# A change to a kernel

A Trainium2 kernel in Tile for eight cores. Each change is traced through the code before it is run; then its result is given, and at the end why.

## The inputs

From the reference program:

~~~python
D_MODEL = 1024
BATCH = 1
SEQ = 2048
DEPTH = 2
N_MEM = 256
N_MIXERS = 2
N_A = (DEPTH + 1) // 2
N_B = DEPTH // 2
MIX_WIDTH = D_MODEL
MEM_HEADS = 4
MEM_HEAD_DIM = MIX_WIDTH // 4 // MEM_HEADS
MEM_WIDTH = MEM_HEADS * MEM_HEAD_DIM
MIXER_WIDTH = MIX_WIDTH - MEM_WIDTH
GLA_HEADS = 4
GLA_DV = MIXER_WIDTH // GLA_HEADS
GLA_DK = GLA_DV // 2
GLA_HK = GLA_HEADS * GLA_DK
GLA_GATE_RANK = 16
GLA_GATE_TAU = 16.0
GLA_CHUNK = 64
GLA_IN = 2 * GLA_HK + MIXER_WIDTH + GLA_GATE_RANK + MEM_WIDTH + MIX_WIDTH
DIL_GROUPS = ((128, 1), (512, 4), (2048, 16))
DIL_HEADS = 6
DIL_HEAD_DIM = MIXER_WIDTH // DIL_HEADS
DIL_IN = len(DIL_GROUPS) * 3 * MIXER_WIDTH + MEM_WIDTH + MIX_WIDTH
ROPE_THETA = 500000.0
ROPE_DIM = DIL_HEAD_DIM // 4
NORM_EPS = 1e-6
kernel_name = "hybrid_gla_dilated_memxattn"
_drawn_inputs = setup_float32
def setup_float32(seed: int = 0) -> dict:
    key = jax.random.key(0)
    ks = jax.random.split(key, 16)
    f32 = jnp.float32
    nrm = lambda k, shape, scale: jax.random.normal(k, shape, f32) * scale
    return {
        "x": nrm(ks[0], (BATCH, SEQ, D_MODEL), 1.0),
        "mem": nrm(ks[1], (BATCH, N_MEM, D_MODEL), 1.0),
        "mem_norm_w": 1.0 + nrm(ks[2], (D_MODEL,), 0.02),
        "norm_w": 1.0 + nrm(ks[3], (DEPTH, D_MODEL), 0.02),
        "w_memkv": nrm(ks[4], (DEPTH, D_MODEL, 2 * MEM_WIDTH), D_MODEL ** -0.5),
        "w_out": nrm(ks[5], (DEPTH, MIX_WIDTH, D_MODEL), MIX_WIDTH ** -0.5),
        "w_in_a": nrm(ks[6], (N_A, D_MODEL, GLA_IN), D_MODEL ** -0.5),
        "w_gate_up": nrm(ks[7], (N_A, GLA_GATE_RANK, GLA_HK), GLA_GATE_RANK ** -0.5),
        "b_gate": nrm(ks[8], (N_A, GLA_HK), 0.1),
        "gla_norm_w": 1.0 + nrm(ks[9], (N_A, GLA_DV), 0.02),
        "w_in_b": nrm(ks[10], (N_B, D_MODEL, DIL_IN), D_MODEL ** -0.5),
        "final_norm_w": 1.0 + nrm(ks[11], (D_MODEL,), 0.02),
    }
def setup_float32(seed=0):
    import zlib
    import numpy as np
    out = dict(_drawn_inputs(seed))
    spreads = {}
    factors = {'mem_norm_w': 8.0,
     'norm_w': 3.057,
     'b_gate': 2.872,
     'gla_norm_w': 5.984,
     'final_norm_w': 2.829}
    for name, (base, spread) in spreads.items():
        noise = np.random.default_rng([zlib.crc32(name.encode()), seed]).standard_normal(out[name].shape)
        drawn = base * np.exp(spread * noise) if base else spread * noise
        out[name] = __import__('jax').numpy.asarray(drawn.astype(out[name].dtype))
    for name, factor in factors.items():
        out[name] = (out[name] * factor).astype(out[name].dtype)
    return out
def setup_inputs():
    return {k: jnp.asarray(v).astype(jnp.bfloat16) for k, v in setup_float32(0).items()}
~~~

## The kernel

This version passes the check below. Parts that the changes do not touch are left out, as marked.

~~~python
import numpy as np
import ml_dtypes
import concourse.bass as bass
from concourse import mybir
from concourse.libnrt import CoreAddress, get_dma_mask_from_physical, logical_to_physical_core_id
F32 = mybir.dt.float32
BF = mybir.dt.bfloat16
HF = mybir.dt.float16
U16 = mybir.dt.uint16
I32 = mybir.dt.int32
ALU = mybir.AluOpType
ACTF = mybir.ActivationFunctionType
# ... lines 13 to 85 left out
def kernel(tc, ins, outs):
# ... lines 87 to 95 left out
    dsend = nc.dram_tensor("dsend", [512, 396], U16)
    down = nc.dram_tensor("down", [512, 396], U16)
    haloR = nc.dram_tensor("halor", [8, 128, 1536], HF)
# ... lines 99 to 101 left out
    with st:
        cp = st.enter_context(tc.sbuf_pool(name="cp", bufs=1))
        wp = st.enter_context(tc.sbuf_pool(name="wp", bufs=1))
        ap_ = st.enter_context(tc.sbuf_pool(name="ap", bufs=1))
        rp = st.enter_context(tc.sbuf_pool(name="rp", bufs=2))
        ps = st.enter_context(tc.psum_pool(name="ps", bufs=1))
        def big(elems, tag, dt=BF):
            t = ap_.tile([128, elems], BF, name="b_" + tag, tag=tag)
            return t[:] if dt == BF else t[:].bitcast(dt)
        def pst(tag, bufs):
            return ps.tile([128, 512], F32, name=tag, tag=tag, bufs=bufs)
        def mmp():
            return pst("mm", 3)
# ... lines 115 to 119 left out
        def mmt():
            turn[0] += 1
            return (mmp, sct, mmp, ot, mmp, sct)[turn[0] % 6]()
        def weave(main, fill):
            j = 0
            for i, f in enumerate(main):
                f()
                while j < (i + 1) * len(fill) // len(main):
                    fill[j]()
                    j += 1
        def pipe(units):
            n = len(units)
            def slot(i):
                def run():
                    for s_ in range(3):
                        if 0 <= i - s_ < n:
                            units[i - s_][s_]()
                return run
            return [slot(i) for i in range(n + 2)]
        def defer(chunks):
            out_ = []
            prev = None
            def step(f, g):
                def run():
                    if f:
                        f()
                    if g:
                        g()
                return run
            for f, g in chunks:
                out_.append(step(f, prev))
                prev = g
            if prev:
                out_.append(prev)
            return out_
        def trt(name="tr"):
            return ps.tile([128, 1024], HF, name=name, tag="tr", bufs=2)
        A1 = big(3840, "A1")
        def f32s():
            return rp.tile([128, 384], F32, name="f32s", tag="f32", bufs=4)
        def junk_of(w):
            return big(2048, "br")[:, 0:1024] if w else A1[:, 2816:3840]
        flip = [0]
        def evac(o, i, eng=None):
            if eng is None:
                flip[0] ^= 1
                eng = "v" if flip[0] else "s"
            if eng == "v":
                nc.vector.tensor_copy(o, i)
            else:
                nc.scalar.copy(o, i)
        def mm(o, lhsT, rhs, start, stop):
            nc.tensor.matmul(o, lhsT, rhs, start=start, stop=stop)
        nc.scalar.preload_act_table_set("natural_log_exp_and_others")
        V = nc.vector
        xs = ap_.tile([128, 2, 1024], BF, name="xs", tag="x")
        nc.sync.dma_start(out=xs[:, 0, :], in_=x[0, 0:128, :])
        CW = 128 * 4 + 512 + 8
        cst = cp.tile([128, CW], BF, name="cst")
        nc.scalar.dma_start(out=cst[:], in_=t_consts[:, :])
        nc.sync.dma_start(out=xs[:, 1, :], in_=x[0, 128:256, :])
        wgu = cp.tile([32, 384], BF, name="wgu")
        nc.scalar.dma_start(out=wgu[0:16, :], in_=ins["w_gate_up"][0])
        nc.scalar.dma_start(out=wgu[16:17, :], in_=ins["b_gate"][0:1, :])
        nwr = cp.tile([24, 128], BF, name="nwr")
# ... lines 185 to 192 left out
        ind = cst[:, 1024:1026]
        wa = wp.tile([128, 22656], BF, name="wa")
        wA = wa[:, :].rearrange("p (k c) -> p k c", k=8)
        wav = ins["w_in_a"][0].rearrange("(k p) c -> p k c", p=128)
        def ldA(a, b):
# ... lines 198 to 205 stand in the diff
        ms = ap_.tile([128, 2, 1024], BF, name="ms", tag="bT")
        nc.sync.dma_start(out=ms[:], in_=ins["mem"][0].rearrange("(b p) d -> p b d", p=128))
        nc.sync.dma_start(out=wkv, in_=ins["w_memkv"][0].rearrange("(k p) c -> p k c", p=128))
        ldA(1808, 2832)
        mk = cp.tile([128, 84], F32, name="mk")
        nc.sync.dma_start(out=mk[:], in_=t_mk[bass.ds(pid, 1), :, :].rearrange("a p f -> (a p) f"))
        mask0 = cp.tile([128, 256], BF, name="mask0")
        nc.sync.dma_start(out=mask0[:], in_=t_mask0[bass.ds(pid, 1)].rearrange("a p f -> (a p) f"))
        glw = cp.tile([128, 192], BF, name="glw")
# ... lines 215 to 221 left out
        def late_loads(after):
            V.tensor_copy(wo[0:1, 0, 0:1], after)
            V.tensor_copy(wx[0:1, :].rearrange("p (n c) -> p n c", c=1024)[:, 0:17:1, 0:1], after.unsqueeze(1).to_broadcast([1, 17, 1]))
            nc.sync.dma_start(out=wo[:], in_=ins["w_out"][0].rearrange("(k p) c -> p k c", p=128))
            nc.sync.dma_start(out=wqm, in_=wbv[:, :, 6912:7168])
            for pt in range(3):
                ld23(0, pt)
        mhalf = cp.tile([128, 8], F32, name="mhalf")
        nc.gpsimd.memset(mhalf[:], -0.5)
# ... lines 231 to 266 stand in the diff
                for kk in range(2):
                    k = kp * 2 + kk
                    for b in range(2):
                        mm(t[:, (kk * 2 + b) * 128:(kk * 2 + b + 1) * 128], src[:, b, k * 128:(k + 1) * 128], dgs[b][:], True, True)
                for kk in range(2):
                    put(kp * 2 + kk, t[:, kk * 256:(kk + 1) * 256])
        def scale_to(dst, src, col, eng):
            if eng:
                nc.scalar.activation(dst, src, ACTF.Copy, scale=col)
            else:
                V.tensor_scalar_mul(dst, src, col)
        HM = big(4608, "HM", HF)
        hT = HM[:, 0:2048].rearrange("p (k t) -> p k t", k=8)
        memT = HM[:, 2048:4096].rearrange("p (k t) -> p k t", k=8)
        norm_T(xs, lambda k, t: scale_to(hT[:, k, :], t, nw[:, 0, k:k + 1], k % 2), first=True)
        glp = mmt()
        for k in range(8):
            mm(glp[0:16, 0:256], wA[:, k, 1536:1552], hT[:, k, :], k == 0, k == 7)
        glT = ap_.tile([32, 256], HF, name="glT")
# ... lines 286 to 288 left out
        def cut(t_, o_, n_, pat, **kw):
            return t_[:, o_:o_ + n_].rearrange(pat, **kw)
        L = cut(A1, 0, 768, "p (a f) -> p a f", a=2).bitcast(HF)
        ecb = big(3072, "dg", F32).rearrange("p (a j f) -> p a j f", a=2, j=2)
        ec, enc = ecb[:, :, 0], ecb[:, :, 1]
        v = cut(A2, 0, 1536, "p (a f) -> p a f", a=2).bitcast(HF)
        qm = cut(A2, 1536, 1536, "p (a b f) -> p a b f", a=2, b=2)
        AT = cut(A2, 3072, 1024, "p (a h f) -> p a h f", a=2, h=4)
        def projA(b, c0, n):
            p = mmt()
            for k in range(8):
                mm(p[:, :n], hT[:, k, b * 128:(b + 1) * 128], wA[:, k, c0:c0 + n], k == 0, k == 7)
            return p
        for b in range(2):
            z = mmt()
            mm(z[:, :384], glT[0:17, b * 128:(b + 1) * 128], wgu[0:17, :], True, True)
            az = f32s()
            nc.scalar.activation(az[:], z[:, :384], ACTF.Abs)
            nc.scalar.activation(az[:], az[:], ACTF.Exp, scale=-1.0)
            nc.scalar.activation(az[:], az[:], ACTF.Ln, bias=1.0)
            nc.vector.scalar_tensor_tensor(out=L[:, b, :], in0=z[:, :384], scalar=0.0, in1=az[:], op0=ALU.min, op1=ALU.subtract)
        qkp = {}
# ... lines 311 to 316 stand in the diff
            nc.scalar.activation(enc[:, b, :], c[:, :384], ACTF.Exp, scale=-1.0)
        sm = mmt()
        for h in range(4):
            for t in range(2):
                o = (h * 2 + t) * 2
                mm(sm[0:96, o:o + 2], L[:, t, h * 96:(h + 1) * 96], ind, True, True)
        QF = big(3120, "QF")
        Fb = QF[0:96, 2048:2824]
        V.tensor_reduce(out=Fb[:, 768:776].bitcast(F32), in_=sm[0:96, :16].rearrange("p (h t) -> p h t", h=4), axis=AX.X, op=ALU.add)
        es = ap_.tile([96, 4, 2, 2], F32, name="es")
# ... lines 327 to 332 stand in the diff
                evac(v[:, b, j * 384:(j + 1) * 384], p[:, :384])
        dcf = ap_.tile([96, 4, 8], F32, name="dcf")
        V.tensor_mul(dcf[:, :, 0:2], es[:, :, :, 0], es[:, :, :, 1])
        V.tensor_mul(dcf[:, :, 2:3], es[:, :, 1, 0:1], es[:, :, 0, 1:2])
        V.tensor_mul(dcf[:, :, 3:4], dcf[:, :, 1:2], es[:, :, 0, 1:2])
        V.tensor_mul(dcf[:, :, 4:5], dcf[:, :, 0:1], es[:, :, 1, 0:1])
        pre1 = ap_.tile([96, 4, 192], F32, name="pre1", tag="q1")
        d0s = []
        for hp in range(2):
            d0, d1 = mmt(), mmt()
            for hq in range(2):
                h = hp * 2 + hq
                for t, d in ((0, d0), (1, d1)):
                    mm(d[0:96, hq * 192:(hq + 1) * 192], qm[:, t, 1, h * 96:(h + 1) * 96], v[:, t, h * 192:(h + 1) * 192], True, True)
            for hq in range(2):
                h = hp * 2 + hq
                s = slice(hq * 192, (hq + 1) * 192)
                tmp = f32s()[0:96, 0:192]
                nc.scalar.activation(tmp[:], d0[0:96, s], ACTF.Copy, scale=dcf[:, h, 3:4])
                V.scalar_tensor_tensor(out=Fb[:, h * 192:(h + 1) * 192], in0=d1[0:96, s], scalar=es[:, h, 1, 1:2], in1=tmp[:], op0=ALU.mult, op1=ALU.add)
            d0s.append(d0)
        for h in range(4):
            nc.scalar.activation(pre1[:, h, :], d0s[h // 2][0:96, (h % 2) * 192:(h % 2 + 1) * 192], ACTF.Copy, scale=dcf[:, h, 2:3])
        Fr = ap_.tile([96, 8, 776], BF, name="Fr", tag="Fr")
        with tc.collective(replica_groups=GROUPS, shared_outs=[Fr[:]], sems=1, stream="F") as cc:
# ... lines 358 to 366 stand in the diff
            for j in range(2):
                for h in range(4):
                    nc.tensor.transpose(t[0:96, (j * 4 + h) * 128:(j * 4 + h + 1) * 128], qm[:, b, j, h * 96:(h + 1) * 96], ident)
            evac(qT[:, b].rearrange("p a h f -> p (a h f)"), t[0:96, :])
        nc.gpsimd.memset(AT, 0.0)
        for b in range(2):
            a = mmt()
            for h in range(4):
                mm(a[:, h * 128:(h + 1) * 128], qT[:, b, 1, h, :], qT[:, b, 0, h, :], True, True)
            V.copy_predicated(AT[:, b], gmask.bitcast(U16).unsqueeze(1).to_broadcast([128, 4, 128]), a[:].rearrange("p (h f) -> p h f", h=4))
        norm_T(ms, lambda k, t: scale_to(memT[:, k, :], t, nw[:, 2, k:k + 1], k % 2))
        mkv = ap_.tile([128, 2, 128], HF, name="mkv")
        p = mmt()
        for mt in range(2):
            for k in range(8):
                mm(p[:, mt * 128:(mt + 1) * 128], memT[:, k, mt * 128:(mt + 1) * 128], wkv[:, k, :], k == 0, k == 7)
        V.tensor_copy(mkv[:].rearrange("p a f -> p (a f)"), p[:, 0:256])
        MKV = ap_.tile([128, 8, 256], HF, name="MKV")
        with tc.collective(replica_groups=GROUPS, shared_outs=[MKV[:]], sems=1, stream="M") as cc:
            (rs,) = cc.sems
# ... lines 387 to 397 stand in the diff
                    sp = sct()
                    for hp in range(2):
                        mm(sp[:, hp * 256:(hp + 1) * 256], qmT[64 * r:64 * r + 64, hp, b * 128:(b + 1) * 128],
                           mkT[64 * r:64 * r + 64, i, hp, :], True, True)
                    nm = rp.tile([128, 2], F32, name="nm", tag="nm", bufs=4)
# ... lines 403 to 412 stand in the diff
                    t = trt()
                    for hp in range(2):
                        for m in range(2):
# ... lines 416 to 423 stand in the diff
                    o = ot()
# ... lines 425 to 432 stand in the diff
        osb = ap_.tile([128, 2, 1024], BF, name="osb", tag="br")
        qmT = ap_.tile([128, 2, 256], HF, name="qmT", tag="qmT")
        def bil(a):
            return a.rearrange("p (b i l) -> p b i l", b=2, i=4)
        def hTp(k):
            return hT[:, k, :].rearrange("p (b l i) -> p b i l", b=2, i=4)
        def gateA(j, pin=False):
            p = mmp()
            for jj in range(2):
# ... lines 442 to 448 stand in the diff
        M_ = A1[0:96, 768:1216].bitcast(F32).rearrange("p (h j i) -> p h j i", j=7, h=4)
        V.tensor_tensor(out=M_, in0=mk[0:96, 0:56].rearrange("p (j i) -> p j i", j=7).unsqueeze(1).to_broadcast([96, 4, 7, 8]),
                        in1=LD.rearrange("p i h -> p h i").unsqueeze(2).to_broadcast([96, 4, 7, 8]), op=ALU.mult)
# ... lines 452 to 457 stand in the diff
            eng.tensor_tensor(out=dg[:, a:a + 7, :], in0=ident[0:96, 0:96].unsqueeze(1).to_broadcast([96, 7, 96]),
# ... lines 459 to 466 stand in the diff
            for j in range(7):
                mm(s[0:96, 0:192], dg[:, h * 7 + j, :], Fr[:, j, h * 192:(h + 1) * 192], j == 0, j == 6)
            nc.scalar.activation(Sq[:, 0, h, :], s[0:96, 0:192], ACTF.Copy, scale=es[:, h, 0, 0:1])
            V.scalar_tensor_tensor(out=Sq[:, 1, h, :], in0=s[0:96, 0:192], scalar=dcf[:, h, 4:5], in1=pre1[:, h, :], op0=ALU.mult, op1=ALU.add)
        p = mmt()
# ... lines 472 to 478 stand in the diff
            for hp in range(2):
                for mt in range(2):
                    o = ((i * 2 + hp) * 2 + mt) * 128
                    nc.tensor.transpose(t[:, o:o + 128], MKV[:, i * 4 + hp, mt * 128:(mt + 1) * 128], idh)
# ... lines 483 to 492 stand in the diff
                for j in range(2):
                    o_ = mmt()
                    for hq in range(2):
                        h = j * 2 + hq
# ... lines 497 to 511 stand in the diff
                    t = mmt()
                    for c, w, at, hq in ((0, 128, 0, 0), (128, 64, 0, 0), (192, 64, 64, 1), (256, 128, 0, 1)):
                        mm(t[at:at + w, (c // 128) * 128:(c // 128 + 1) * 128], osb[:, b, j * 384 + c:j * 384 + c + w], diags[b, j * 2 + hq][:], True, True)
# ... lines 515 to 524 stand in the diff
        outa = {}
        def outA(b, ks):
            for n in range(2):
                sl = slice(n * 512, (n + 1) * 512)
                if ks[0] == 0:
                    outa[b, n] = mmt() if b else mmp()
                    mm(outa[b, n][:], pm, xs[:, b, sl], True, False)
                p = outa[b, n]
                for k in ks:
                    mm(p[:], bT[:, k, b, :], wo[:, k, sl], False, k == 7)
# ... lines 535 to 550 stand in the diff
            nc.sync.dma_start(out=w1[:, pt], in_=wbv[:, :, pt * 768:(pt + 1) * 768])
        slots[3]()
        oB(1)()
        outA(0, range(6))
        slots[4]()
        slots[5]()
        om_gated(bT, GA)
        outA(0, (6, 7))
        outA(1, range(8))
        hK = ap_.tile([128, 8, 256], HF, name="hK")
        SP_ = big(6208, "Fr", HF)
        sendP = SP_[:, 0:4096].rearrange("p (i h k f) -> p i h k f", i=4, h=2, k=8)
        KV = big(4608, "HM", HF).rearrange("p (s f) -> p s f", s=3)
        def v1(t, j):
            def f():
                p = mmp()
                for k in range(8):
                    mm(p[:, :384], hK[:, k, t * 128:(t + 1) * 128], w1[:, 2, k, j * 384:(j + 1) * 384], k == 0, k == 7)
# ... lines 569 to 577 stand in the diff
                    k = e * 4 + kk
                    mm(t[:, kk * 128:(kk + 1) * 128], x1[:, b, k * 128:(k + 1) * 128], d[:], True, True)
                if e:
                    for kk in range(4):
                        k = e * 4 + kk
                        nc.scalar.activation(hK[:, k, b * 128:(b + 1) * 128], t[:, kk * 128:(kk + 1) * 128], ACTF.Copy, scale=nw[:, 1, k:k + 1])
                else:
# ... lines 585 to 593 stand in the diff
        nc.gpsimd.tensor_copy(sPv[:, :, 1], hKv)
        hP = wa[:, 18432:22528].bitcast(HF).rearrange("p (r f) -> p r f", r=8)
        with tc.collective(replica_groups=GROUPS, shared_outs=[hP], sems=1, stream="P") as cc:
            (rs,) = cc.sems
            inc = cc.remote_dma_broadcast_einops(hP, sendP.rearrange("p i h k f -> p (i h) (k f)"), remote_sem=rs, rearrange="R p S f -> S p R f")
            cc.wait_inc(rs, inc, acquire=[hP])
        RT = big(3072, "dg").bitcast(HF)
        r23 = RT[0:32, 0:2048].rearrange("p (o c f) -> p o c f", o=2, c=2)
        nc.sync.dma_start(out=r23, in_=t_r23[bass.ds(pid, 1)].rearrange("a p o c f -> (a p) o c f"))
        r1 = RT[0:32, 2048:2560].rearrange("p (c f) -> p c f", c=2)
        nc.sync.dma_start(out=r1, in_=t_r1[bass.ds(pid, 1)].rearrange("a p c f -> (a p) c f"))
        qmT2 = ap_.tile([128, 2, 256], HF, name="qmT2", tag="qmT")
        p = mmt()
# ... lines 607 to 613 stand in the diff
        nc.sync.dma_start(out=wg[:], in_=wbv[:, :, 7168:8192])
        def rope(t0, n, C, S, v):
            sw = RT[0:32, 2560:3072]
            V.stream_shuffle(v(sw[:, :n]).bitcast(I32), t0.bitcast(I32), SWAP)
            t1 = rp.tile([32, 512], HF, name="t1", tag="gt")
# ... lines 619 to 626 left out
        def qk_evac(o, i, scaled):
            flip[0] ^= 1
            if scaled:
                if flip[0]:
                    V.tensor_scalar_mul(o, i, SC)
                else:
                    nc.scalar.mul(o, i, SC)
            else:
                evac(o, i, "v" if flip[0] else "s")
        def unit(q, kk, nk, mask, negm, den, vs, o_of, fin_):
            n = nk * 128
            st_ = {}
            def A():
                s = sct()
                sv = s[:, :n]
                mm(sv if nk == 1 else sv.rearrange("p (a f) -> p a f", a=2), q, kk, True, True)
                sm_ = f32s()
                V.tensor_tensor_reduce(out=sm_[:, :n], in0=sv, in1=mask, scale=-1.0, scalar=3.0e38, op0=ALU.add, op1=ALU.min, accum_out=negm)
                P = rp.tile([128, 256], HF, name="P", tag="P", bufs=4)
                nc.scalar.activation(P[:, :n], sm_[:, :n], ACTF.Exp, scale=-1.0, bias=negm, accum_out=den)
                st_["P"] = P
            def B():
                t = trt()
                for m in range(nk):
                    nc.tensor.transpose(t[:, m * 128:(m + 1) * 128], st_["P"][:, m * 128:(m + 1) * 128], idh)
                PT = rp.tile([128, 256], HF, name="PT", tag="PT", bufs=4)
                evac(PT[:, :n], t[:, :n])
                st_["PT"] = PT
            def C():
                o = o_of()
                for m in range(nk):
                    mm(o, st_["PT"][:, m * 128:(m + 1) * 128], vs[m], m == 0, m == nk - 1)
# ... lines 659 to 671 left out
        hPk = big(4096, "A2", HF).rearrange("p (k f) -> p k f", k=8)
        for k in range(8):
            (V if k % 2 else nc.gpsimd).tensor_copy(hPk[:, k, :].rearrange("p (r f) -> p r f", r=8), hPv[:, k])
        OS = A1[:, 0:3168].rearrange("p (g j f) -> p g j f", g=2, j=4)
        QA = big(6208, "Fr", HF)
# ... lines 677 to 679 left out
        DG = wa[:, 12944:17552].bitcast(HF).rearrange("p (g q h f) -> p g q h f", g=3, q=4, h=3)
        Vs = [ap_.tile([128, 1536], HF, name="V2a", tag="Sq"), QF2[:, 1584:3120].bitcast(HF)]
        qTs = [QA[:, g * 3072:(g + 1) * 3072].rearrange("p (a h f) -> p a h f", a=2, h=3) for g in range(2)]
        V2s = [Vs[g][:, :].rearrange("p (j f) -> p j f", j=4) for g in range(2)]
        def proj23(g):
            qT2, V2 = qTs[g], V2s[g]
            def qk(h, a):
                dst = qT2[:, a, h, :]
                def f():
                    p = mmp()
                    for k in range(8):
                        mm(p[:].rearrange("p (r f) -> p r f", r=8), w23[:, g, a, k, h * 128:(h + 1) * 128], hPv[:, k], k == 0, k == 7)
                    if g == 0:
                        qk_evac(dst, p[:], a == 0)
                    else:
                        qk_evac(dst.rearrange("p (q m) -> p q m", q=4), p[:].rearrange("p (m q) -> p q m", q=4), a == 0)
                return f, lambda: rope(dst[0:32], 512, r23[:, g, 0, :], r23[:, g, 1, :], same)
            def vv(j):
                def f():
                    p = mmp()
                    for k in range(8):
                        if g == 0:
                            lhs = hPk[:, k, j * 128:(j + 1) * 128]
                        else:
                            lhs = hPk[:, k, :].rearrange("p (m q) -> p m q", q=4)[:, :, j]
                        mm(p[:, :384], lhs, w23[:, g, 2, k, :], k == 0, k == 7)
                    evac(V2[:, j, :], p[:, :384])
                return f, None
            qs, vs = [qk(h, a) for h in range(3) for a in range(2)], [vv(j) for j in range(4)]
            return defer(qs[:2] + vs + qs[2:] if g else qs + vs)
        def attn23(g):
# ... lines 711 to 719 left out
            def fin0(j):
                def run(o):
                    evac(OS[:, 0, j, 0:384], o[:, :384])
                    nc.sync.dma_start(out=dsend[j * 128:(j + 1) * 128, :], in_=OS[:, 0, j, :].bitcast(U16))
                return run
            def fin1(h):
                def run(o):
                    for e in range(2):
                        evac(OS[:, 1, e * 2:e * 2 + 2, h * 128:(h + 1) * 128], o[:, e * 256:(e + 1) * 256].rearrange("p (j f) -> p j f", j=2), "vs"[e])
# ... lines 729 to 737 left out
        def send_o(g):
            dst = ORt[:, g + 1].rearrange("p q f -> p (q f)").bitcast(U16)
            src = OS[:, 1].rearrange("p q f -> p (q f)").bitcast(U16) if g else dsend[:, :].rearrange("(p q) f -> p (q f)", q=4)
            with tc.collective(replica_groups=GROUPS, shared_outs=[dst], sems=1, stream="O%d" % g) as cc:
                (rs,) = cc.sems
                inc = cc.remote_dma_broadcast_einops(dst, src, remote_sem=rs, rearrange="R (S m) c -> S (R m) c")
                cc.wait_inc(rs, inc, acquire=[dst])
        q1 = ap_.tile([128, 6, 256], HF, name="q1", tag="q1")
        def k1(h):
            t = KV[:, 1:3, h * 128:(h + 1) * 128]
            def f():
                p = mmp()
                for k in range(8):
                    mm(p[:, :256], w1[:, 1, k, h * 128:(h + 1) * 128], hK[:, k, :], k == 0, k == 7)
                qk_evac(t, two(p[:, :256]), False)
            return f, lambda: rope(t[0:32], 256, r1[:, 0, :], r1[:, 1, :], two)
        def q1_(h):
            def f():
                p = mmp()
                for k in range(8):
                    mm(p[:, :256], w1[:, 0, k, h * 128:(h + 1) * 128], hK[:, k, :], k == 0, k == 7)
                qk_evac(q1[:, h, :], p[:, :256], True)
# ... lines 760 to 767 left out
        def attn1(b):
            units = []
            for hp in range(2):
                specs = []
                stt_ = o1[:, b, hp, 384:396].bitcast(F32)
                for hq in range(3):
                    h = hp * 3 + hq
                    hs, vs = slice(h * 128, (h + 1) * 128), slice(768 + h * 128, 768 + (h + 1) * 128)
                    specs.append((q1[:, h, b * 128:(b + 1) * 128], KV[:, b:b + 2, hs], 2, mask0[:] if b == 0 else maskp,
                                  stt_[:, hq:hq + 1], stt_[:, 3 + hq:4 + hq], [KV[:, b, vs], KV[:, b + 1, vs]]))
                def fin_(o, hp=hp):
                    evac(o1[:, b, hp, 0:384], o[:, :384])
                    nc.sync.dma_start(out=down[:, :].rearrange("(i h b l) f -> b h i l f", i=4, h=2, b=2)[b, hp], in_=o1[:, b, hp, :].bitcast(U16))
                units += trio(specs, fin_)
            return units
        GT = ap_.tile([128, 8, 256], HF, name="GT", tag="G")
        def gateB(*blocks):
            def run():
                p = mmp()
                for jj, blk in enumerate(blocks):
                    for k in range(8):
                        mm(p[:, jj * 256:(jj + 1) * 256], wg[:, k, blk * 128:(blk + 1) * 128], hK[:, k, :], k == 0, k == 7)
                gate_half(p, GT[:, blocks[0]:blocks[1] + 1:blocks[1] - blocks[0], :], lambda a: a.rearrange("p (a f) -> p a f", a=2))
            return run
        for f in defer([k1(h) for h in range(6)] + [v1(1, 0), v1(1, 1)]):
            f()
        halo()
        for f in defer([q1_(h) for h in range(6)]):
# ... lines 796 to 802 stand in the diff
        done_ = 0
        for i, f in enumerate(proj23(1)):
            f()
            for _ in range((2, 2, 2, 2, 2, 2, 2, 2, 1, 2, 7)[i]):
                slots[done_]()
# ... lines 808 to 811 left out
        bT = ap_.tile([128, 8, 2, 128], HF, name="bT", tag="bT")
        om_gated(bT, GT)
        outp = {}
        def out_mm(b, n, ks, last):
            for k in ks:
                mm(outp[b, n][:], bT[:, k, b, :], wo[:, k, n * 512:(n + 1) * 512], False, k == last)
        def out_begin(b):
            for n in range(2):
                outp[b, n] = mmt()
                mm(outp[b, n][:], idh, x1[:, b, n * 512:(n + 1) * 512], True, False)
                out_mm(b, n, (6, 7), None)
        out_begin(0)
        stv = ORt[:, :, :, 384:396].bitcast(F32)
        ng, dn = stv[:, :, :, 0:3], stv[:, :, :, 3:6]
        Wt = ap_.tile([128, 3, 4, 3], F32, name="Wt")
        Tt = ap_.tile([128, 3, 4, 3], F32, name="Tt")
# ... lines 828 to 835 stand in the diff
        nc.scalar.activation(Wt[:], Wt[:], ACTF.Exp)
        V.tensor_mul(Tt[:], Wt[:], dn)
        V.tensor_reduce(out=mn[:, 0], in_=Tt[:].rearrange("p g q s -> p q s g"), axis=AX.X, op=ALU.add)
        V.reciprocal(mn[:, 1], mn[:, 0])
        V.tensor_mul(Wt[:], Wt[:], mn[:, 1:2].to_broadcast([128, 3, 4, 3]))
# ... lines 841 to 847 left out
        for hh in range(3):
            bank = mmt()
            bv = bank[:].rearrange("p (a i m q) -> p a i m q", a=4, i=4, m=8)
            for q in range(4):
                for g in range(3):
                    d, w = DG[:, g, q, hh], Wt[:, g, q, hh:hh + 1]
                    e = (q * 3 + g) % 4
                    if (hh, q * 3 + g) in ((1, 7), (1, 10), (2, 1), (2, 5), (2, 9)):
                        nc.gpsimd.tensor_scalar_mul(d, idhalf[:], w)
                    elif e == 3:
                        nc.scalar.activation(d, idhalf[:], ACTF.Copy, scale=w)
                    else:
                        V.tensor_scalar_mul(d, idhalf[:], w)
            for q in range(4):
                for g in range(3):
                    mm(bv[:, :, :, :, q], ORt[:, g, q, hh * 128:(hh + 1) * 128], DG[:, g, q, hh].rearrange("p (i a m) -> p a i m", i=4, a=4), g == 0, g == 2)
# ... lines 864 to 867 left out
        tc.keep_in_program_order(nc.scalar.preload_act_table_set("natural_log_exp_and_others"))
# ... lines 869 to 881 left out
        with tc.collective(replica_groups=GROUPS, shared_outs=[v_[:, 1:8] for v_ in views], sems=len(pieces), stream="Z") as cc:
            for b in range(2):
                if b:
                    out_begin(1)
                ss = rp.tile([128, 8], F32, name="ss", tag="ss", bufs=4)
                for n in range(2):
# ... lines 888 to 890 left out
                    nc.scalar.activation(junk_of(0)[:, sl], outp[b, n][:], ACTF.Square, accum_out=ss[:, n + 1:n + 2])
# ... lines 892 to 894 left out
                V.tensor_add(ss[:, 0:1], ss[:, 1:2], ss[:, 2:3])
                nc.scalar.activation(ss[:, 3:4], ss[:, 0:1], ACTF.Ln, scale=1.0 / 1024, bias=eps[:, 0:1])
                nc.scalar.activation(ss[:, 4:5], ss[:, 3:4], ACTF.Exp, scale=-0.5)
                for i, (pb, c, w) in enumerate(pieces):
                    if pb == b:
                        scale_to(views[i][:, 0], xw[:, b, c:c + w], ss[:, 4:5], c == 512)
            gather_to_first(tc, cc, list(zip(cc.sems, views)))
        with tc.If(pid == 0):
            for (b, c, w), view in zip(pieces, views):
                for q in range(4):
                    nc.sync.dma_start(out=ov[b, q][:, :, c:c + w], in_=view[q * 32:(q + 1) * 32])
~~~

## The check

Each version is built for the chip and then run in the instruction-level simulator with its race detector on. The run must end, and the outputs must be finite and agree with the reference within bounds. A version can fail by a data race, a semaphore race, a deadlock, NaN or inf, wrong values, a read of memory that it has not written, or a refusal by the build. The simulator fills memory that was never written with NaN and refuses most reads of bytes that still belong to an earlier tile. Tile gives a tile its slot at its first write; tiles of one tag take their slots in the order in which the code first writes them, while other ready work may be reordered; a deadlock over slots is found when the kernel is built.

## Change 1, to the kernel above

~~~diff
--- before.py
+++ after.py
@@ -198,8 +198,8 @@
             nc.sync.dma_start(out=wA[:, :, a:b], in_=wav[:, :, a:b])
         ldA(1536, 1808)
         ldA(384, 768)
+        ldA(0, 384)
         ldA(768, 1536)
-        ldA(0, 384)
         wx = wp.tile([128, 18432], BF, name="wx")
         wkv = wx[:, 15360:16384].rearrange("p (k c) -> p k c", k=8)
         wqm = wx[:, 16384:18432].rearrange("p (k c) -> p k c", k=8)
@@ -231,36 +231,39 @@
         idh = cp.tile([128, 128], HF, name="idh")
         V.tensor_copy(idh[:], ident)
         idh = idh[:]
+        id32 = cp.tile([128, 128], HF, name="id32")
+        V.tensor_scalar_mul(id32[:], idh, 32.0)
+        id32 = id32[:]
         pm = cp.tile([128, 128], HF, name="pm")
         V.tensor_copy(pm[:].rearrange("p (i l) -> p i l", i=4), ident.rearrange("p (l i) -> p i l", i=4))
         pm = pm[:]
+        idhalf = ap_.tile([128, 128], HF, name="idhalf")
+        V.tensor_scalar_mul(idhalf[:], idh, 0.5)
         nwc = cp.tile([128, 24], F32, name="nw")
         nw = nwc[:, 0:24].rearrange("p (n k) -> p n k", n=3)
         nwt = trt()[:].bitcast(BF)
         nc.tensor.transpose(nwt[:, 0:24], nwr[0:24, :], ident[0:24, 0:24])
         V.tensor_copy(nwc[:, 0:24], nwt[:, 0:24])
-        def rstd_of(ss, n, D, den2=1.0):
+        def rstd_of(ss, n, D, extra=None):
             r = rp.tile([128, 8], F32, name="rstd", tag="rstd", bufs=4)
-            V.tensor_scalar(out=r[:, :n], in0=ss, scalar1=den2 / D, scalar2=den2 * 1e-6, op0=ALU.mult, op1=ALU.add)
-            nc.gpsimd.tensor_tensor(out=r[:, :n], in0=r[:, :n], in1=mhalf[:, :n], op=ALU.pow)
+            if extra is None:
+                nc.gpsimd.scalar_tensor_tensor(out=r[:, :n], in0=ss, scalar=D * 1e-6, in1=mhalf[:, :n], op0=ALU.add, op1=ALU.pow)
+            else:
+                nc.gpsimd.tensor_scalar_add(ss, ss, D * 1e-6)
+                nc.gpsimd.scalar_tensor_tensor(out=r[:, :n], in0=ss, scalar=extra, in1=mhalf[:, :n], op0=ALU.add, op1=ALU.pow)
             return r
-        def norm_T(src, put, sums=None, first=False):
+        def norm_T(src, put, first=False):
             dgs = []
             for b in range(2):
-                if sums:
-                    ss = sums[b]
-                else:
-                    ss = rp.tile([128, 8], F32, name="ss", tag="ss", bufs=4)
-                    junk = junk_of(b)
-                if sums:
-                    pass
-                elif b and not first:
+                ss = rp.tile([128, 8], F32, name="ss", tag="ss", bufs=4)
+                junk = junk_of(b)
+                if b and not first:
                     V.scalar_tensor_tensor(out=junk, in0=src[:, b, :], scalar=1.0, in1=src[:, b, :], op0=ALU.mult, op1=ALU.mult, accum_out=ss[:, 0:1])
                 else:
                     nc.scalar.activation(junk, src[:, b, :], ACTF.Square, accum_out=ss[:, 0:1])
                 r = rstd_of(ss[:, 0:1], 1, 1024)
                 d = rp.tile([128, 128], HF, name="dgn", tag="dgn", bufs=4)
-                V.tensor_scalar_mul(d[:], idh, r[:, 0:1])
+                V.tensor_scalar_mul(d[:], id32, r[:, 0:1])
                 dgs.append(d)
             for kp in range(4):
                 t = mmt()
@@ -311,6 +314,8 @@
         for b in range(2):
             qkp[b, 1] = projA(b, 384, 384)
         for b in range(2):
+            qkp[b, 0] = projA(b, 0, 384)
+        for b in range(2):
             c = mmt()
             mm(c[:, :384], umid, L[:, b, :], True, True)
             nc.scalar.activation(ec[:, b, :], c[:, :384], ACTF.Exp)
@@ -327,6 +332,7 @@
         nc.scalar.activation(es[:].rearrange("p a b c -> p (a b c)"), sm[0:96, :16], ACTF.Exp)
         for b in range(2):
             nc.vector.tensor_mul(qm[:, b, 1, :], qkp[b, 1][:, :384], enc[:, b, :])
+            nc.vector.scalar_tensor_tensor(out=qm[:, b, 0, :], in0=qkp[b, 0][:, :384], scalar=96.0 ** -0.5, in1=ec[:, b, :], op0=ALU.mult, op1=ALU.mult)
         for b in range(2):
             for j in range(2):
                 p = projA(b, 768 + j * 384, 384)
@@ -358,9 +364,6 @@
             (rs,) = cc.sems
             inc = cc.remote_dma_broadcast_einops(Fr[:].bitcast(U16), Fb.bitcast(U16), remote_sem=rs, repeat="R p f -> S p R f")
             cc.wait_inc(rs, inc, acquire=[Fr[:]])
-        for b in range(2):
-            p = projA(b, 0, 384)
-            nc.vector.scalar_tensor_tensor(out=qm[:, b, 0, :], in0=p[:, :384], scalar=96.0 ** -0.5, in1=ec[:, b, :], op0=ALU.mult, op1=ALU.mult)
         qT = QF[0:96, 0:2048].rearrange("p (a b h f) -> p a b h f", a=2, b=2, h=4)
         for b in range(2):
             t = trt()[:].bitcast(BF)
@@ -387,11 +390,13 @@
             inc = cc.remote_dma_broadcast_einops(MKV[:], mkv[:].rearrange("p a f -> p (a f)"), remote_sem=rs, repeat="R p f -> S p R f")
             cc.wait_inc(rs, inc, acquire=[MKV[:]])
         late_loads(mkv[0:1, 0, 0:1])
-        def gate_half(p, dst, view=lambda a: a):
+        def gate_half(p, dst, view=lambda a: a, pin=False):
             t = rp.tile([128, 512], HF, name="gt", tag="gt")
-            nc.scalar.activation(t[:], p[:], ACTF.Tanh, scale=0.5)
+            th = nc.scalar.activation(t[:], p[:], ACTF.Tanh, scale=0.5)
+            if pin:
+                tc.keep_in_program_order(th)
             return V.scalar_tensor_tensor(out=dst, in0=view(t[:]), scalar=1.0, in1=view(p[:]), op0=ALU.add, op1=ALU.mult)
-        def mem_units(i, qmT, done):
+        def mem_units(i, qmT):
             def make(b, r):
                 st_ = {}
                 def A():
@@ -403,10 +408,9 @@
                     den = rp.tile([128, 2], F32, name="mden", tag="mden", bufs=4)
                     P = rp.tile([128, 2, 256], HF, name="mP", tag="mP", bufs=2)
                     V.tensor_reduce(out=nm[:], in_=sp[:].rearrange("p (a f) -> p a f", a=2), axis=AX.X, op=ALU.max, negate=True)
-                    V.tensor_scalar_mul(nm[:], nm[:], 0.125)
                     for hp in range(2):
                         nc.scalar.activation(P[:, hp, :], sp[:, hp * 256:(hp + 1) * 256], ACTF.Exp,
-                                             bias=nm[:, hp:hp + 1], scale=0.125, accum_out=den[:, hp:hp + 1])
+                                             bias=nm[:, hp:hp + 1], accum_out=den[:, hp:hp + 1])
                     st_["P"], st_["den"] = P, den
                 def B():
                     P, den = st_["P"], st_["den"]
@@ -416,8 +420,6 @@
                             nc.tensor.transpose(t[:, (hp * 2 + m) * 128:(hp * 2 + m + 1) * 128], P[:, hp, m * 128:(m + 1) * 128], idh)
                     PT = rp.tile([128, 2, 2, 128], HF, name="mPT", tag="mPT", bufs=2)
                     evac(PT[:].rearrange("p a b f -> p (a b f)"), t[:, 0:512])
-                    V.reciprocal(den[:], den[:])
-                    V.tensor_scalar_mul(den[:], den[:], 0.5)
                     st_["PT"] = PT
                 def C():
                     PT, den = st_["PT"], st_["den"]
@@ -425,8 +427,8 @@
                     for hp in range(2):
                         for m in range(2):
                             mm(o[:, hp * 64:(hp + 1) * 64], PT[:, hp, m, :], MKV[:, i * 4 + 2 + hp, m * 128 + r * 64:m * 128 + r * 64 + 64], m == 0, m == 1)
-                    for hp in range(2):
-                        done(b, hp * 2 + r, o[:, hp * 64:(hp + 1) * 64], den[:, hp:hp + 1])
+                    V.tensor_tensor(out=om[:, b, :].rearrange("p (a r f) -> p a r f", a=2, r=2)[:, :, r], in0=o[:, 0:128].rearrange("p (a f) -> p a f", a=2),
+                                    in1=den[:].unsqueeze(2).to_broadcast([128, 2, 64]), op=ALU.divide)
                 return A, B, C
             return [make(b, r) for b in range(2) for r in range(2)]
         GA = ap_.tile([128, 8, 256], HF, name="GA", tag="G")
@@ -442,7 +444,7 @@
                 c0 = 1808 + (j * 2 + jj) * 128
                 for k in range(8):
                     mm(bil(p[:, jj * 256:(jj + 1) * 256]), wA[:, k, c0:c0 + 128], hTp(k), k == 0, k == 7)
-            g = gate_half(p, GA[:, j * 2:j * 2 + 2, :].rearrange("p a f -> p (a f)"))
+            g = gate_half(p, GA[:, j * 2:j * 2 + 2, :].rearrange("p a f -> p (a f)"), pin=pin)
             if pin:
                 tc.keep_in_program_order(g)
         LD = Fr[:, :, 768:776].bitcast(F32)
@@ -452,6 +454,7 @@
         E = ap_.tile([96, 28], F32, name="E")
         V.tensor_reduce(out=E[:].rearrange("p (h j) -> p h j", j=7), in_=M_, axis=AX.X, op=ALU.add)
         V.tensor_add(E[:], E[:], mk[0:96, 56:84])
+        gateA(0)
         nc.scalar.activation(E[:], E[:], ACTF.Exp)
         dg = big(3072, "dg")[0:96, 0:2688].rearrange("p (j f) -> p j f", j=28)
         for eng, a in ((nc.vector, 0), (nc.gpsimd, 7), (nc.vector, 14)):
@@ -459,8 +462,7 @@
                               in1=E[:, a:a + 7].unsqueeze(2).to_broadcast([96, 7, 96]), op=ALU.mult)
         for a in range(21, 28):
             nc.scalar.activation(dg[:, a, :], ident[0:96, 0:96], ACTF.Copy, scale=E[:, a:a + 1])
-        gateA(0, True)
-        gateA(1)
+        gateA(1, True)
         Sq = ap_.tile([96, 2, 4, 192], BF, name="Sq", tag="Sq")
         for h in range(4):
             s = mmt()
@@ -472,7 +474,7 @@
         for hp in range(2):
             for k in range(8):
                 mm(bil(p[:, hp * 256:(hp + 1) * 256]), wA[:, k, 1552 + hp * 128:1552 + (hp + 1) * 128], hTp(k), k == 0, k == 7)
-        evac(qmT[:].rearrange("p a f -> p (a f)"), p[:])
+        V.tensor_scalar_mul(qmT[:].rearrange("p a f -> p (a f)"), p[:], 0.125)
         mkT = ap_.tile([128, 2, 2, 256], HF, name="mkT")
         t = trt()
         for i in range(2):
@@ -483,10 +485,8 @@
         for i in range(2):
             evac(mkT[:, i].rearrange("p a f -> p (a f)"), t[:, i * 512:(i + 1) * 512])
         om = ap_.tile([128, 2, 256], HF, name="om", tag="om")
-        def done_om(b, h, o, den):
-            V.tensor_scalar_mul(om[:, b, h * 64:(h + 1) * 64], o, den)
         bT = ap_.tile([128, 8, 2, 128], HF, name="bT", tag="bT")
-        diags = {}
+        diags, rg = {}, {}
         def oA(b):
             def run():
                 ss = rp.tile([128, 8], F32, name="ssg", tag="ss", bufs=4)
@@ -497,15 +497,20 @@
                         o = o_[:, hq * 192:(hq + 1) * 192]
                         mm(o, AT[:, b, h, :], v[:, b, h * 192:(h + 1) * 192], True, False)
                         mm(o, qT[:, b, 0, h, :], Sq[:, b, h, :], False, True)
-                        nc.scalar.activation(junk_of(0)[:, :192], o, ACTF.Square, accum_out=ss[:, h:h + 1])
+                    for hq in range(2):
+                        h = j * 2 + hq
+                        nc.scalar.activation(junk_of(0)[:, :192], o_[:, hq * 192:(hq + 1) * 192], ACTF.Square, accum_out=ss[:, h:h + 1])
                     V.tensor_mul(osb[:, b, j * 384:(j + 1) * 384].rearrange("p (h f) -> p h f", h=2), o_[:, :384].rearrange("p (h f) -> p h f", h=2),
                                  glw[:].unsqueeze(1).to_broadcast([128, 2, 192]))
-                r = rstd_of(ss[:, :4], 4, 192, 4.0)
-                for h in range(4):
-                    d = rp.tile([128, 128], HF, name="dgo", tag="dgn", bufs=4)
-                    scale_to(d[:], pm, r[:, h:h + 1], h % 2)
-                    diags[b, h] = d
+                rg[b] = rstd_of(ss[:, :4], 4, 192)
             return run
+        def oD(b):
+            for h in range(4):
+                d = rp.tile([128, 128], HF, name="dgo", tag="dgn", bufs=4)
+                ins_ = V.tensor_scalar(out=d[:], in0=pm, scalar1=rg[b][:, h:h + 1], scalar2=0.5 * 192.0 ** 0.5, op0=ALU.mult, op1=ALU.mult)
+                if h == 0:
+                    tc.keep_in_program_order(ins_)
+                diags[b, h] = d
         def oB(b):
             def run():
                 for j in range(2):
@@ -515,10 +520,10 @@
                     V.tensor_mul(bT[:, j * 3:j * 3 + 3, b, :], t[:, :384].rearrange("p (k f) -> p k f", k=3), GA[:, j * 3:j * 3 + 3, b * 128:(b + 1) * 128])
             return run
         def om_gated(bT, G_):
-            t = trt()
+            t = mmt()
             for kk in range(2):
                 for b in range(2):
-                    nc.tensor.transpose(t[:, (kk * 2 + b) * 128:(kk * 2 + b + 1) * 128], om[:, b, kk * 128:(kk + 1) * 128], idh)
+                    mm(t[:, (kk * 2 + b) * 128:(kk * 2 + b + 1) * 128], om[:, b, kk * 128:(kk + 1) * 128], idhalf[:], True, True)
             V.tensor_mul(bT[:, 6:8].rearrange("p k b f -> p (k b f)"), t[:, 0:512], G_[:, 6:8, :].rearrange("p k f -> p (k f)"))
         x1 = ap_.tile([128, 2, 1024], HF, name="x1")
         sums = [rp.tile([128, 8], F32, name="ss", tag="ss", bufs=4) for _ in range(2)]
@@ -535,16 +540,16 @@
                 if ks[-1] == 7:
                     nc.scalar.activation(junk_of(0)[:, sl], p[:], ACTF.Square, accum_out=sums[b][:, n + 1:n + 2])
                     V.tensor_copy(x1[:, b, sl], p[:])
-            if ks[-1] == 7:
-                V.tensor_add(sums[b][:, 0:1], sums[b][:, 1:2], sums[b][:, 2:3])
-        slots = pipe(mem_units(0, qmT, done_om))
+        slots = pipe(mem_units(0, qmT))
         oA(0)()
         slots[0]()
         oA(1)()
         gateA(2)
         slots[1]()
+        oD(0)
         oB(0)()
         slots[2]()
+        oD(1)
         gateA(3)
         w1 = wa[:, 0:18432].rearrange("p (a k c) -> p a k c", a=3, k=8)
         for pt in (2, 1, 0):
@@ -569,9 +574,9 @@
                 evac(KV[:, t + 1, 768 + j * 384:768 + (j + 1) * 384], p[:, :384])
             return f, None
         def norm_half(b):
-            r = rstd_of(sums[b][:, 0:1], 1, 1024)
+            r = rstd_of(sums[b][:, 1:2], 1, 1024, sums[b][:, 2:3])
             d = rp.tile([128, 128], HF, name="dgn", tag="dgn", bufs=4)
-            V.tensor_scalar_mul(d[:], idh, r[:, 0:1])
+            V.tensor_scalar_mul(d[:], id32, r[:, 0:1])
             for e in range(2):
                 t = mmt()
                 for kk in range(4):
@@ -585,9 +590,9 @@
                     V.tensor_tensor(out=hK[:, 0:4, b * 128:(b + 1) * 128], in0=t[:].rearrange("p (k f) -> p k f", k=4),
                                     in1=nw[:, 1, 0:4].unsqueeze(2).to_broadcast([128, 4, 128]), op=ALU.mult)
         norm_half(0)
-        for f in defer([v1(0, 0), v1(0, 1)]):
-            f()
+        v1(0, 0)[0]()
         norm_half(1)
+        v1(0, 1)[0]()
         hKv = hK[:].rearrange("p k (b i l) -> p i (k b) l", b=2, i=4)
         sPv = sendP.rearrange("p i h k (b l) -> p i h (k b) l", b=2)
         V.tensor_copy(sPv[:, :, 0], hKv)
@@ -607,7 +612,7 @@
         for hp in range(2):
             for k in range(8):
                 mm(p[:, hp * 256:(hp + 1) * 256], wqm[:, k, hp * 128:(hp + 1) * 128], hK[:, k, :], k == 0, k == 7)
-        evac(qmT2[:].rearrange("p a f -> p (a f)"), p[:])
+        nc.scalar.mul(qmT2[:].rearrange("p a f -> p (a f)"), p[:], 0.125)
         for pt in range(3):
             ld23(1, pt)
         wg = wp.tile([128, 8, 1024], BF, name="wg", tag="wo")
@@ -796,7 +801,7 @@
             f()
         wo = wa[:, 0:8192].rearrange("p (k c) -> p k c", k=8)
         nc.sync.dma_start(out=wo, in_=ins["w_out"][1].rearrange("(k p) c -> p k c", p=128))
-        weave(proj23(0), pipe(attn1(1) + mem_units(1, qmT2, done_om) + attn1(0)))
+        weave(proj23(0), pipe(attn1(1) + mem_units(1, qmT2) + attn1(0)))
         nc.sync.dma_start(out=ORt[:, 0].rearrange("p q f -> p (q f)").bitcast(U16), in_=down[:, :].rearrange("(p q) f -> p (q f)", q=4))
         slots = pipe(attn23(0) + attn23(1))
         slots[13] = (lambda f: lambda: (f(), send_o(0)))(slots[13])
@@ -828,8 +833,6 @@
         mn = ap_.tile([128, 2, 4, 3], F32, name="mn")
         eps = ap_.tile([128, 1], F32, name="eps")
         nc.gpsimd.memset(eps[:], 1e-6)
-        idhalf = ap_.tile([128, 128], HF, name="idhalf")
-        V.tensor_scalar_mul(idhalf[:], idh, 0.5)
         V.tensor_tensor(out=mn[:, 0], in0=ng[:, 0], in1=ng[:, 1], op=ALU.min)
         V.tensor_tensor(out=mn[:, 1], in0=mn[:, 0], in1=ng[:, 2], op=ALU.min)
         V.tensor_tensor(out=Wt[:], in0=mn[:, 1:2].to_broadcast([128, 3, 4, 3]), in1=ng, op=ALU.subtract)
~~~

### Trace

1. Hunks in order.
- `ldA(0, 384)` now precedes `ldA(768, 1536)`.
- `id32` is new in `cp`; `idhalf` moves to the top.
- `rstd_of` and `norm_T` are rewritten (GPSIMD, tags `rstd`, `ss`, `dgn`).
- `qkp[b, 0]` is projected early, and `qm[:, b, 0]` is written early (tags mm, sc, o).
- `gate_half` gains a pin.
- `mem_units` drops `done` and its scaling; `den` now divides.
- `gateA(0)` moves above the Exp of `E`; `gateA(1)` is pinned.
- `qmT` and `qmT2` are scaled by 0.125.
- `oA` splits into `oA` and `oD`.
- `om_gated` uses matmuls in `mmt()`.
- The `sums` addition moves into `norm_half`, which interleaves with `v1`.
- The late `idhalf` goes.

2. Loads. The column ranges 0:384 and 768:1536 of `wA` are disjoint, so swapping two writes changes no bytes. Readers wait through Tile's dependencies.

3. Norm arithmetic. The old value was (ss/D + 1e-6)^-0.5. The new `op0=ALU.add, op1=ALU.pow` gives (ss + D·1e-6)^-0.5, smaller by sqrt(D). For D=1024 the missing factor is 32, supplied by `V.tensor_scalar_mul(id32[:], idh, 32.0)`. For D=192 the old `den2=4.0` gave half the rstd; now `scalar2=0.5 * 192.0 ** 0.5` restores it. With ss near 1024, r is near 1/32 in F32 and d near 1 in HF: no underflow.

4. `extra`. `norm_half(b)` passes `sums[b][:, 1:2]` and `[:, 2:3]`. Both are written by the Squares in `outA`, n=0 to column 1 and n=1 to column 2, before `norm_half` in code. The first GPSIMD instruction adds 1024e-6 to column 1 in place, the second adds column 2 and raises to -0.5. Both touch the same partitions, so each core reads its own share, and Tile sees the dependency. Column 0 is no longer read there, so dropping its write leaves no unwritten read. Operands are SBUF, which GPSIMD may reach. The earlier code already ran `ALU.pow` on GPSIMD; whether its `scalar_tensor_tensor` accepts this pair is not something the Trainium skill says.

5. New names. `id32` and `idhalf` are written from `idh` after `V.tensor_copy(idh[:], ident)`. `mhalf` is set earlier. First reads follow, in `norm_T` and `om_gated`. `idhalf` keeps its pool and name; `id32` adds 256 bytes per partition. The SBUF total cannot be formed with lines left out.

6. PSUM around `qkp`. Does holding four projections starve `sm`? The rotation mm, sct, mm, ot, mm, sct covers six banks: any six consecutive calls use 3 mm, 2 sct, 1 ot. If `turn` starts at 0 and no hidden call intervenes, `norm_T` makes 4 calls, `glp` 1, `z` 2. Then the four `qkp` tiles are calls 8 to 11 (mm, ot, mm, sct), `c` calls 12 and 13 (mm, sct), `sm` call 14 (mm). The third mm slot, that of `c` for b=0, frees after its two Exps, so `sm` gets it. With another phase, `sm` might need the slot of `qkp[0, 1]`, whose release is the later `tensor_mul` into `qm[:, 0, 1]`. That multiply needs only `enc[:, 0]` and `qkp`, not `sm`; it is ready work that can be moved ahead. No cycle in either phase. The four `v` projections follow all the `qm` reads in code.

7. `qm[:, b, 0]`. The `scalar_tensor_tensor` takes one PSUM input and `ec` from SBUF, both written above. Its bytes in A2, columns 1536 to 3072, are disjoint from `v` (0 to 1536). The F matmuls read `qm[:, t, 1]`; the transposes reading half 0 still come later.

8. Pins. Could `tc.keep_in_program_order(th)` wait for something later? Ahead of `gateA(1, True)` stand `gateA(0)`, the Exp of `E`, and the `dg` builds. They need `LD` from stream F, sent earlier by every core, and slots released by earlier readers: `gt` has 2 buffers, each consumed by the next Vector instruction. `E` is complete before its Exp; `gateA(0)` touches neither `E` nor `M_`. Nothing found ahead of the pin depends on something behind it.

9. `oD`. `dgn` has 4 slots. `oD(0)` takes four after the `norm_T(ms)` ones were read. `oD(1)` takes four more, and needs the matmuls of `oB(0)`, which stand above it in code: `oD(0)`, `oB(0)`, `slots[2]`, `oD(1)`. `oB(0)` multiplies by `GA` blocks 0 to 5, filled by `gateA(0)` to `gateA(2)`, all earlier. The pin on h=0 therefore closes no loop. `rg[0]` and `rg[1]` hold 2 of 4 `rstd` slots until `oD`, and no other `rstd_of` runs between.

10. Memory attention. Before: exp(0.125·s - 0.125·max). Now q carries 0.125 (exact in HF barring subnormals), and bias is minus the max of the scaled scores: equal. `den` is unscaled and read in `C`; pipelining keeps about three of 4 `mden` alive. The output view `(a r f)` at r addresses (hp·2+r)·64: r=0 gives columns 0 and 128, r=1 gives 64 and 192, as `done_om` did. `in0` is [128,2,64] PSUM, `in1` a broadcast SBUF [128,2,64]: one PSUM tensor input, which the Trainium skill's PSUM page permits. VectorE has divide steps according to its VectorE page.

11. The half. `om` is now full size, and `idhalf` restores 0.5 in `om_gated`, for both layers. `mm(..., om, idhalf[:])` computes om.T·0.5 into four disjoint 128-column groups of one F32 bank. Each is a single matmul with start and stop, so clearing has-written bits loses no partial sum. The following `V.tensor_mul` has one PSUM input.

12. Bank pressure from `om_gated`. In layer 0, `outa[0, 0]` and `outa[0, 1]` hold two of three mm slots. One more `mmt()` needs an mm, sct or ot slot: the third mm is free, and sct and ot are released by `slots[5]`. In layer 1 it precedes `out_begin(0)`, so nothing is held; afterwards two held banks plus three `bank` tiles fit in six. `out_begin(1)` then takes positions six and seven; the seventh may reuse that of `outp[0, 0]`, read by b=0's instructions earlier in code.

13. `oA` splitting. Both heads' matmuls finish their start/stop pairs sequentially in separate columns before the Squares: the second group's start comes after the first stopped, so no accumulation is cut.

14. `norm_half` interleave. `v1(0, j)` reads `hK[:, k, 0:128]`, written by `norm_half(0)`. Running `norm_half(1)` between the two writes columns 128 to 256. Disjoint.

15. Weighing. All scalings cancel, and slot waits end on earlier or independent readers. The riskiest access is the `sm` bank with four `qkp` tiles held, closed by `qm[:, b, 1, :]` depending only on `qkp` and `enc`. What remains is acceptance of the GPSIMD `add`/`pow` and Vector `divide` forms and 256 bytes of space. The forecast is a pass.

Verdict before the run: it passes the check (chance of passing: 83 in 100).

### Result

The version was refused by the build.

~~~text
ValueError: I-164: Engine Pool is invalid for TensorScalarPtr instruction. Must be DVE. A scalar_tensor_tensor runs only on the Vector engine (DVE), and the compiler refuses the program. Use nc.vector.scalar_tensor_tensor
~~~

## Trying a fix

The message refuses a `scalar_tensor_tensor` issued on Pool, named there `TensorScalarPtr`; that form runs only on the Vector engine. The change wrote it twice in `rstd_of`, once in each branch, as `nc.gpsimd.scalar_tensor_tensor` with `op0=ALU.add, op1=ALU.pow`. Step 4 left the engine's acceptance open and did not find this fault. The first call of `norm_T` already reaches the branch without `extra`; `norm_half` reaches the other. Every other printed `scalar_tensor_tensor` is on Vector. The repair must supply (ss + extra + D·1e-6)^-0.5 in forms that Pool takes. The kernel before the change ran `tensor_tensor` with `ALU.pow` against `mhalf` on Pool, so keeping the power there avoids asking whether Vector takes it. The additions become a `tensor_scalar_add` into `r` and a `tensor_tensor` add of `extra`, keeping the change's Pool-only norm.

~~~diff
--- before.py
+++ after.py
@@ -247,9 +247,8 @@
         def rstd_of(ss, n, D, extra=None):
             r = rp.tile([128, 8], F32, name="rstd", tag="rstd", bufs=4)
-            if extra is None:
-                nc.gpsimd.scalar_tensor_tensor(out=r[:, :n], in0=ss, scalar=D * 1e-6, in1=mhalf[:, :n], op0=ALU.add, op1=ALU.pow)
-            else:
-                nc.gpsimd.tensor_scalar_add(ss, ss, D * 1e-6)
-                nc.gpsimd.scalar_tensor_tensor(out=r[:, :n], in0=ss, scalar=extra, in1=mhalf[:, :n], op0=ALU.add, op1=ALU.pow)
+            nc.gpsimd.tensor_scalar_add(r[:, :n], ss, D * 1e-6)
+            if extra is not None:
+                nc.gpsimd.tensor_tensor(out=r[:, :n], in0=r[:, :n], in1=extra, op=ALU.add)
+            nc.gpsimd.tensor_tensor(out=r[:, :n], in0=r[:, :n], in1=mhalf[:, :n], op=ALU.pow)
             return r
         def norm_T(src, put, first=False):
~~~

No `scalar_tensor_tensor` stays on Pool, and the value in `r` is the one the change meant, so `id32` and the 192 factor still cancel. `extra` is one column and `n` is 1 there, so shapes match. No tile or slot is added. The refusal came early in the build, so a later one may be hidden: Vector `ALU.divide` with a PSUM input, the pins, or space for `id32`. Those weigh moderately against a pass. Chance of passing: 83 in 100.

The patched version stopped with an error in the simulator.

~~~text
concourse.bass_interp.WorkerFailure: Worker process crashed during simulation: 1 (exit code 1), 2 (exit code 1), 3 (exit code 1), 4 (exit code 1), 6 (exit code 1), 7 (exit code 1), 8 (exit code 1)
Worker 1 raised NotImplementedError: DVE TensorTensor wait:S[PE_88]>=313 out=[dt.float16@om_611_set:[[512, 128], [128, 2], [1, 64]]] in=[dt.float32@o_737_set:[[512, 128], [1, 128]], dt.float32@mden_640_set:[[2, 128], [1, 2], [0, 64]]] op=AluOpType.divide  update:S[DVE_88]++1 layer=timed_kernel: divide has no VectorE implementation on trn2 (neuron-cc rejects it); use GpSimd
(The other workers' errors are in this exception's `raised`, and on stderr.)
~~~

### A second try, on top of the first

The first fault is gone: the build finished and the simulator ran as far as layer 0's memory attention, so the Pool additions and power were accepted. A second fault now shows. The message refuses a Vector `tensor_tensor` with `divide`, which has no VectorE implementation on trn2. Its output view [128, 2] by [1, 64] is `om`, its inputs are the PSUM tile `o` and the broadcast `mden`: the line that the change put into `C` of `mem_units`. Step 11's half in `idhalf` is untouched by it. GpSimd, which the message offers, cannot read `o` in PSUM. The repair must supply o/den from forms Vector runs: `V.reciprocal(den[:], den[:])`, used by `B` before the change, followed by the same single instruction with `ALU.mult`. No other printed line uses `ALU.divide`.

~~~diff
--- before.py
+++ after.py
@@ -427,6 +427,7 @@
                         for m in range(2):
                             mm(o[:, hp * 64:(hp + 1) * 64], PT[:, hp, m, :], MKV[:, i * 4 + 2 + hp, m * 128 + r * 64:m * 128 + r * 64 + 64], m == 0, m == 1)
+                    V.reciprocal(den[:], den[:])
                     V.tensor_tensor(out=om[:, b, :].rearrange("p (a r f) -> p a r f", a=2, r=2)[:, :, r], in0=o[:, 0:128].rearrange("p (a f) -> p a f", a=2),
-                                    in1=den[:].unsqueeze(2).to_broadcast([128, 2, 64]), op=ALU.divide)
+                                    in1=den[:].unsqueeze(2).to_broadcast([128, 2, 64]), op=ALU.mult)
                 return A, B, C
             return [make(b, r) for b in range(2) for r in range(2)]
~~~

Reciprocal and multiply are both forms that the passing kernel ran on Vector, and `den` is an F32 tile read nowhere else after `C`. `den` is a sum containing exp of zero, so it is at least about 1. The `mden` slots live no longer than before. The build already accepted slots and space. What remains is a race or a value error later in the run, which the stop in layer 0 may hide. Chance of passing: 89 in 100.

The patched version passed the check.

The run confirms both repairs together, with values within bounds; it was not made on a chip. Only this run took the `extra` branch's values through to a compared output. The patch cures both faults and adds no ordering beyond data dependencies. It gives up the fusion of addition and power and the single-instruction division, and keeps the rest of the change. The printed code shows no further place to mend.

## Why change 1 failed

Two rules decide the case, both from the messages. A `scalar_tensor_tensor` is a Vector instruction, whatever its two operations are. The kernel before the change kept to this: `rstd_of` did its multiply and add with `V.tensor_scalar` and ran only the power on GPSIMD, as a `tensor_tensor`.

The second is that `ALU.divide` has no Vector implementation on trn2. The build of the first try let `ALU.divide` through; the simulator stopped at it, and its message adds that neuron-cc rejects the form. Before the change `B` took the reciprocal of `den`, and `done_om` only multiplied.

On a chip. The build refuses this version, so no program exists and nothing reaches a chip.

The trace in hindsight. Step 4 came near and left the question open: whether GPSIMD's `scalar_tensor_tensor` "accepts this pair". It took the doubt to be about the operations `add` and `pow`, and leaned on "The earlier code already ran `ALU.pow` on GPSIMD". That earlier call was a `tensor_tensor`, a different instruction, so it showed nothing about this form. In the printed code this was the first `scalar_tensor_tensor` on GPSIMD, which is a warning sign; the rule itself comes from the message.

Step 10 made the same kind of slip. The Trainium skill's page "VectorE: DVE Perf Modes" describes the divide steps for `Reciprocal`, which does not show that `tensor_tensor` takes `ALU.divide`, and the first try's run showed that it does not.

Step 6 ends with a false sentence that played no part in the failure: the four `v` projections follow the reads of `qkp` that write `qm`, but they stand before the F matmuls and the transposes, which read `qm`.

Step 15 called the `sm` bank the riskiest access, although step 6 had closed it. It listed the GPSIMD and Vector forms as open, yet forecast a pass. Of its open points both forms failed, and the 256 bytes of space did no harm in the patched version.

To carry over. When a change fuses or moves work into a new instruction, check the whole form: engine, instruction and operation together. `scalar_tensor_tensor` is accepted only on the Vector engine, and Vector has no `divide` on trn2. An operation that already ran in another instruction, or that serves inside a reciprocal, does not prove the new form legal.
